# A change to a kernel

A Trainium2 kernel in raw Bass. Each change is traced through the code before it is run; then its result is given, and at the end why.

## The inputs

From the reference program:

~~~python
D_MODEL = 1024
BATCH = 1
SEQ = 512
DEPTH = 2
CHUNK = 64
N_META = 16
Q_BLOCK = 128
EPS = 1e-5
N_A_LAYERS = DEPTH // 2
N_B_LAYERS = DEPTH - N_A_LAYERS
DIFF_HEAD_DIM = 64
DIFF_HEADS = D_MODEL // (2 * DIFF_HEAD_DIM)
DIFF_V_DIM = 2 * DIFF_HEAD_DIM
ROPE_THETA = 500000.0
ROT_DIM = DIFF_HEAD_DIM // 4
MLA_HEADS = D_MODEL // 64
MLA_NOPE = 64
MLA_ROPE = 32
MLA_V = 64
Q_LORA = 3 * D_MODEL // 8
KV_LORA = D_MODEL // 4
MLA_ROPE_THETA = 10000.0
D_FF = 128 * ((8 * D_MODEL // 3 + 127) // 128)
CONV_W = 3
DEPTH_2 = 1
CONV_WIDTH = D_MODEL
CONV_K = 3
HEAD_DIM = 64
N_Q_HEADS = 8
N_KV_HEADS = 2
GQA_GROUP = N_Q_HEADS // N_KV_HEADS
WINDOW = 128
BLOCK = WINDOW
ROPE_THETA_2 = 10000.0
Q_WIDTH = N_Q_HEADS * HEAD_DIM
KV_WIDTH = N_KV_HEADS * HEAD_DIM
D_FF_2 = 2816
FFN_CONV_K = 3
IN_SIZES = (CONV_WIDTH, CONV_WIDTH, CONV_WIDTH, Q_WIDTH, KV_WIDTH, KV_WIDTH, D_MODEL, D_MODEL)
IN_WIDTH = sum(IN_SIZES)
IN_SPLITS = tuple(int(c) for c in np.cumsum(IN_SIZES)[:-1])
def setup_inputs(seed=0):
    out = dict(first_inputs(seed))
    for name, value in second_inputs(seed + 1).items():
        if name != "x":
            out[name + "_2"] = value
    return out
def setup_inputs(seed=0):
    import zlib
    import numpy as np
    out = dict(_drawn_inputs(seed))
    spreads = {}
    factors = {'kv_norm': 8.0,
     'kv_a_norm': 8.0,
     'b_attn_norm': 8.0,
     'b_q_a_norm': 8.0,
     'ffn_conv_b': 7.058,
     'norm_mix_w_2': 2.924,
     'b_attn_out_2': 44.136,
     'sinks_2': 43.346,
     'norm_ffn_w_2': 13.546,
     'ffn_conv_b_2': 18.775,
     'norm_final_w_2': 8.3,
     'b_in_2': 3.637}
    for name, (base, spread) in spreads.items():
        noise = np.random.default_rng([zlib.crc32(name.encode()), seed]).standard_normal(out[name].shape)
        drawn = base * np.exp(spread * noise) if base else spread * noise
        out[name] = __import__('jax').numpy.asarray(drawn.astype(out[name].dtype))
    for name, factor in factors.items():
        out[name] = (out[name] * factor).astype(out[name].dtype)
    return out
~~~

## The kernel

This version passes the check below. Parts that the changes do not touch are left out, as marked.

~~~python
from collections import namedtuple
from contextlib import ExitStack
import numpy as np
import concourse.bass as bass
from concourse import mybir
F32 = mybir.dt.float32
F32R = mybir.dt.float32r
I32 = mybir.dt.int32
ALU = mybir.AluOpType
ACT = mybir.ActivationFunctionType
AX = mybir.AxisListType
P = 128
D = 1024
KD = D // P
META = 16
SEQ = 512
T1 = META + SEQ
T2 = SEQ
T3 = SEQ + 4
CH = T1 // 2
# ... lines 21 to 98 left out
def ring(j):
    return (j + 2 * len([d for d in DOWNS.values() if d.j < j])) % 4
def chunk_slot(d, p, c):
    return (2 * ring(d.j) + 7 * p + c) % 8
def after_down(j):
    return j - KD in [d.j for d in DOWNS.values()]
# ... lines 105 to 141 left out
UNIT_COLS = (528, 400, 272, 144, 128)
HEAD_KEYS = 512 - UNIT_COLS[1]
# ... lines 144 to 162 left out
def wait(eng, semaphore, value):
    if not isinstance(value, int) or value > 0:
        eng.wait_ge(semaphore, value)
def program(nc, x_t, stream, params, positions, out):
    tabs_dram = nc.inline_tensor(rotary_tables(), "rotary_tables").ap()
    consts_dram = nc.inline_tensor(shape_constants(), "shape_constants").ap()
    with ExitStack() as ctx:
# ... lines 170 to 185 left out
        small = sb("small", [P, 128])
# ... lines 187 to 228 left out
        prob_b = [carve(n) for n in UNIT_COLS[:4]] + prob_b
# ... lines 230 to 248 left out
                                                    offset=form_at + n * 4 * 12 * (T1 // 2))
                            for n, part in enumerate(("hi", "lo"))]
        w_flat = w_raw[:, :, :].rearrange("p a n -> p (a n)")
        chunks_hi = w_hi[:, :, :].rearrange("p a (b n) -> p (a b) n", b=2)
        chunks_lo = w_lo[:, :, :].rearrange("p a (b n) -> p (a b) n", b=2)
        at[0] = 0
        y_val = carve(2 * T2).rearrange("p (a t) -> p a t", a=2)
        cc_val = carve(T2)
        cx_val = carve(T2)
        cb_val = carve(T2)
        mix_pad = carve(T2 + 2)
        mix_conv = carve(T2)
        mix_val = carve(T2)
        merged = (mix_val, mix_conv)
        o2 = carve(4 * T2).rearrange("p (g t) -> p g t", g=4)
        at_gates = at[0]
        k2 = carve(2 * T2).rearrange("p (g t) -> p g t", g=2)
        q2 = carve(4 * T2).rearrange("p (g t) -> p g t", g=4)
        vt2 = carve(T2)
        v2 = carve(T2).rearrange("p (b n) -> p b n", b=4)
        prob2 = carve(4 * 256).rearrange("p (i k) -> p i k", i=4)
        pt2 = carve(2 * 512).rearrange("p (b n) -> p b n", b=2)
        cos2 = carve(T2)
        sin2 = carve(T2)
        at_tables2 = at[0]
        swapped2 = carve(T2)
        at[0] = at_gates
        gates = carve(2 * KD * T2).rearrange("p (g t) -> p g t", g=2 * KD)
        at[0] = at_tables2
        ang, turns, red, pos_f = [carve(T2) for _ in range(4)]
        pos_i = turns.bitcast(I32)
        neg_max_b = small[:, 80:90]
        sums_b = small[:, 90:100]
        recips_b = small[:, 100:110]
        neg_max = small[:, 0:8]
        sums = small[:, 8:16]
        recips = small[:, 16:24]
        neg_lam = small[:, 24:25]
        lam_dot = small[:, 26:28]
        lam_exp = small[:, 28:30]
        sub_gain = small[:, 32:33]
        eps = small[:, 33:34]
        gain_c = small[:, 72:80]
        max2 = small[:, 40:44]
        neg2 = small[:, 44:48]
        sink_arg = small[:, 48:52]
        sink_exp = small[:, 52:56]
        sum2 = small[:, 56:60]
        den2 = small[:, 60:64]
        rec2 = small[:, 64:68]
        acc2 = o2[:, 0, :]
        sq2 = o2[:, 1:3, :]
        mean2 = sq[:, 0, 0:T2]
        r2 = sq[:, 1, 0:T2]
        r_c = acc[:, 0:T2]
        ps = ctx.enter_context(nc.psum_tensor("ps", [P, 8, 512], F32))
        flat = ps[:, :, :].rearrange("p b c -> p (b c)")
        x_loaded = [sem(f"x_loaded{i}") for i in range(4)]
        par_loaded = sem("par_loaded")
        cst_loaded = sem("cst_loaded")
        tab_loaded = sem("tab_loaded")
        tab2_loaded = sem("tab2_loaded")
        pos_loaded = sem("pos_loaded")
        raw_loaded = [sem(f"raw_loaded{i}") for i in range(4)]
        hi_ready = sem("hi_ready")
        lo_ready = sem("lo_ready")
        first_hi_done = sem("first_hi_done")
        first_lo_done = sem("first_lo_done")
        half_done = sem("half_done")
# ... lines 318 to 360 left out
        s_done = sem("s_done")
        corner_set = sem("corner_set")
        max_done = sem("max_done")
        exp_done = sem("exp_done")
# ... lines 365 to 417 left out
        form_hi_done = sem("form_hi_done")
        form_ready = sem("form_ready")
        u_copied = sem("u_copied")
        post_step = sem("post_step")
        WHOLE = KD // 2
        HALF = T2 // 2
        HALVES_OF_T = (slice(0, HALF), slice(HALF, T2))
        def last_root(n):
            return ps[:, 7 - 2 * n, 0:HALF]
        def token_half(n):
            return slice(META + n * HALF, META + (n + 1) * HALF)
        def part_result(m, n):
            if n:
                return ps[:, (2 * (m % 2), 2 * (m % 2), 1, 3)[m - WHOLE], (0, 0, HALF, HALF)[m - WHOLE]:][:, 0:HALF]
            return ps[:, (1, 3, 4, 5)[m - WHOLE], 0:HALF]
        def first_bank(hd, p):
            return p % 2 + (2 if isinstance(hd, int) and hd == 0 and p // 2 == 1 else 0)
        def chunks(T):
            return [(0, 0, T2)] if T == T2 else [(0, 0, T // 2), (1, T // 2, T // 2)]
        def result(j, T):
            b = 2 * (j % 2)
            return ps[:, b, 0:T2] if T == T2 else ps[:, b:b + 2, 0:T // 2]
        def cut(ap, T):
            return ap if T == T2 else ap.rearrange("p (c n) -> p c n", c=2)
        def tok(T):
            return slice(T1 - T, T1)
        def pcol(name, i=0):
            return par[:, PAR[name] + i:PAR[name] + i + 1]
        UNITS = 5
        def unit(idx):
            t = 4 - idx
# ... lines 449 to 455 stand in the diff
            return prob[:, slot // 2, slot % 2, :]
        def scores_b(idx):
            at_ = (3 * 512 - HEAD_KEYS, 2 * 512, 4 * 512, 4 * 512 + 272, 4 * 512 + 416)[idx]
            t, nq, _ = unit(idx)
            return flat[0:nq, at_:at_ + META + P * t]
        def transposed_b(idx):
            at_ = (5 * 512, 7 * 512, 5 * 512, 6 * 512, 5 * 512 + 384)[idx]
            return flat[:, at_:at_ + P * (5 - idx)]
        def output_b(h, idx):
            rows = slice(64 * (idx % 2), 64 * (idx % 2) + 64)
            nq = unit(idx)[1]
            bank = (3, 3, 2, 2, 2)[idx] if h + 1 < HEADS_B else (4, 4, 7, 7, 7)[idx]
            return ps[rows, bank, 0:P] if idx < 4 else ps[rows, bank, P:P + nq]
        def group_end(idx):
            return 2 if idx < 2 else 5
        def column_b(h, idx):
            return 5 * (h % 2) + idx
        def rows_b(h):
            return slice(64 * (h % 2), 64 * (h % 2) + 64)
        def rope_rows_b(h):
            return slice(0, ROPE) if h % 2 else slice(NOPE, QB)
        def piece_end(piece):
            if closes_half(piece):
                return half_done, J_P + half_of(piece) + 1
            n = PIECES.index(piece)
            return piece_done, len([p for p in PIECES[:n + 1] if not closes_half(p)])
        def pieces_until(kind, n):
            return PIECES.index((kind, n)) + 1
        def used_at(d, p, c):
            if c == C_A22:
# ... lines 486 to 551 left out
        def _(pool):
# ... lines 553 to 567 left out
            def lo_chunk(d, p, c):
# ... lines 569 to 571 left out
                src, slot = chunk_source(d, p, c), chunk_slot(d, p, c)
                for n in range(0, CHUNK, CHUNK // 2):
                    cols = slice(n, n + CHUNK // 2)
                    last = nc.gpsimd.tensor_tensor(chunks_lo[:, slot, cols], src[:, cols],
                                                   chunks_hi[:, slot, cols].bitcast(F32), ALU.subtract)
                last.then_inc(*((lo_ready, 2) if c == C_A22 else (chunk_lo, 1)))
            def first_lo_part():
                for n in range(LO_CUTS):
                    if n == 0:
                        pool.wait_ge(first_hi_done, 1)
                    elif n == LO_CUTS // 2:
# ... lines 583 to 593 left out
            for d in DOWNS.values():
# ... lines 595 to 612 left out
        def _(pe):
# ... lines 614 to 694 left out
            def product(d, p, c, q0=0, q1=4):
# ... lines 696 to 712 left out
                out_ap, slot = ps[:, bank, 0:d.T // 2], chunk_slot(d, p, c)
                for q in range(q0, q1):
# ... lines 715 to 720 left out
                    wh, wl = chunks_hi[:, slot, q * P:q * P + P], chunks_lo[:, slot, q * P:q * P + P]
# ... lines 722 to 734 left out
            def ffn(j, tl, x0, g0, T, norm, Tn=None, layer=0):
                Tn = Tn or T
                for n, g in enumerate(GROUPS):
# ... lines 738 to 742 left out
                    elif norm == N_F2 and n == len(GROUPS) - 1:
# ... lines 744 to 754 left out
            def last_tiles(j, tl, blocks):
                for n in range(2):
                    for m in range(WHOLE, KD):
                        if n == 0:
                            pe.wait_ge(lo_ready, j + m + 1)
                        elif m < WHOLE + 2:
# ... lines 761 to 809 left out
            def piece_a(hd, p, summed=None):
# ... lines 811 to 815 left out
                    pe.wait_ge(chunk_taken, 6 * hd + p - 1)
                if p == 0 and summed is not None:
                    pe.wait_ge(ln_done, N_SUB + summed + 1)
                for k in range(KD):
                    b = KD * m + k
                    if not c and (k == 0 or b % 6 == 0):
                        pe.wait_ge(lo_ready, J_A + 4 * hd + b // 6 + 1)
                    last = passes(ps[:, bank, 0:CH], J_A + b // 6, b % 6, x_hi, x_lo, k,
                                  slice(c * CH, c * CH + CH), k == 0, k == KD - 1)
                    if c and (b % 6 == 5):
                        last.then_inc(half_done, 1)
                if p < 5:
                    last.then_inc(chunk_done, 1)
            def raise_clock():
                for _ in range(15):
                    nc.tensor.matmul(ps[:, 5, 0:P], ones[:, :], ones[:, :], start=True, stop=True)
            def first_keys(k):
                if k < 6:
                    pe.wait_ge(*((first_lo_done, k // 2 + 1) if k < 2 * (LO_CUTS - 1) else (lo_ready, J_A + 1)))
                else:
                    pe.wait_ge(lo_ready, J_A + 2)
                pe.wait_ge(x_ready, X_A + k + 1)
                for c in range(2):
                    last = passes(ps[:, c, 0:CH], J_A + k // 6, k % 6, x_hi, x_lo, k,
                                  slice(c * CH, c * CH + CH), k == 0, k == KD - 1)
                    if k == KD - 1:
                        last.then_inc(chunk_done, 1)
                if k == 5:
                    pe.wait_ge(lo_ready, J_A + 1)
                    last.then_inc(half_done, 1)
            def scores(hd, turn, idx):
# ... lines 847 to 853 stand in the diff
                    q = q_buf[rows, turn % 2, q0:q0 + P]
                    nk = META + P * t
                    for k0, k1 in ((0, nk),) if idx else ((0, CH), (CH, nk)):
                        last = nc.tensor.matmul(flat[:, b + k0:b + k1], q, k_buf[rows, turn % 2, k0:k1],
                                                start=True, stop=True)
                last.then_inc(s_done, 1)
            def transposes(hd, turn, idx):
                t, nq, _ = unit(idx)
                u = 5 * hd + idx
                pb = prob_of(prob_slot(turn, idx))
                pe.wait_ge(a_ready, u + 1)
                wait(pe, pt_ready, u)
                if idx == 0:
                    pe.wait_ge(v_ready, hd + 1)
                    wait(pe, o_taken, u)
                for b in range(t):
                    last = nc.tensor.transpose(ps[:, 6, b * P:b * P + nq],
                                               pb[0:nq, META + b * P:META + b * P + P], ident[0:nq, 0:nq])
                bank, c = (6, t * P) if t < 4 else (7, 0)
                last = nc.tensor.transpose(ps[:, bank, c:c + P], pb[:, 0:P], ident)
                last.then_inc(t_done, 1)
            def values(hd, turn, idx):
                t, nq, _ = unit(idx)
                u = 5 * hd + idx
                up, par_ = (turn + idx) % 2, turn % 2
                pe.wait_ge(pt_ready, u + 1)
                wait(pe, o_taken, u)
                o = ps[:, 7, P:P + nq]
                for b in range(t):
                    nc.tensor.matmul(o, v_tok[:, par_, b * P:b * P + P], pt[:, up, b * P:b * P + nq],
                                     start=b == 0, stop=False)
                nc.tensor.matmul(o, v_meta[:, par_, 0:P], pt_meta[:, up, 0:nq],
                                 start=t == 0, stop=True).then_inc(pv_done, 1)
            def value_transposes(hd, par_):
# ... lines 888 to 890 left out
                for b in range(4):
                    nc.tensor.transpose(ps[:, 6, b * P:b * P + P], vt_buf[:, META + b * P:META + b * P + P], ident)
                nc.tensor.transpose(ps[:, 7, 0:P], vt_buf[:, 0:P], ident).then_inc(vt_done, 1)
            def value_group(n):
                b, c = divmod(n, 2)
                t0, nt = (META + P * b, P) if b < 4 else (0, META)
# ... lines 897 to 907 left out
            def piece_b(piece):
# ... lines 909 to 913 left out
                for c in range(2):
                    for k in range(n):
                        last = passes(ps[:, c, 0:CH], j, b0 + k, x_hi, x_lo, k0 + k, slice(c * CH, c * CH + CH),
                                      k == 0, k == n - 1)
                last.then_inc(piece_end(piece)[0], 1)
            def scores_of_b(h, idx):
# ... lines 920 to 930 left out
                for k0, k1 in ((HEAD_KEYS, META + P * t), (0, HEAD_KEYS)) if idx == 0 else ((0, META + P * t),):
# ... lines 932 to 936 left out
            def transposes_b(h, idx):
# ... lines 938 to 940 left out
                for b in range(t):
                    nc.tensor.transpose(dst[:, b * P:b * P + P], pb[:, META + b * P:META + b * P + P], ident)
# ... lines 943 to 958 left out
            def head_b(h):
# ... lines 960 to 964 left out
                    fills = [lambda: output_blocks(0, 0, 0, 5)]
                elif h == HEADS_B - 2:
                    fills = [lambda: output_blocks(0, 1, 0, 6)]
                elif not more:
                    fills = [lambda: (output_blocks(0, 0, 5), output_blocks(0, 1, 6)), lambda: output_blocks(1, 0, 0, 6)]
                fills += [None] * (2 - len(fills))
                transposes_b(h, 0), transposes_b(h, 1)
                if more:
                    scores_of_b(h + 1, 0), scores_of_b(h + 1, 1)
                else:
                    pe.wait_ge(o_taken_b, 5 * h)
                if fills[0]:
                    fills[0]()
                if more:
                    for idx in range(2, 5):
                        scores_of_b(h + 1, idx)
                for idx in range(2, 5):
                    transposes_b(h, idx)
                values_of_b(h, 0, 1).then_inc(pv_done_b, 2)
                if fills[1]:
                    fills[1]()
                values_of_b(h, 2, 3)
                values_of_b(h, 4).then_inc(pv_done_b, 3)
                if not more:
                    output_blocks(1, 1, 0, 6)
            def sub_sum(n, par_, bank0=0, pieces=0):
                pe.wait_ge(r_ready, N_SUB + n)
                norm_sum(SQ[N_SUB] + n + 1, T1, sq[:, par_, :], sq_ready, bank0, pieces)
            def wo_blocks(m, n, b0, b1):
                pair_blocks(J_WO, TL_WO, m, n, KD, g_hi, g_lo, T1, (g_ready, G_WO), b0, b1)
# ... lines 995 to 1004 stand in the diff
                    step(values, idx)
                    if idx == 3:
                        piece_a(hd + 1, 4)
                if sums:
                    sub_sum(hd - 1, 1 - par_, 0, 6 * hd + 11)
# ... lines 1010 to 1025 stand in the diff
                transposes(hd, par_, 4)
                wo_blocks(0, 0, 6, 7), wo_blocks(0, 1, 6, 7)
                values(hd, par_, 4)
                pe.wait_ge(exp_done, 5 * HEADS_A)
                pe.wait_ge(r_ready, N_SUB + HEADS_A - 1)
                wo_blocks(1, 0, 0, 3)
                sub_sum(HEADS_A - 1, 1, 4)
                wo_blocks(1, 0, 3, 6), wo_blocks(1, 1, 0, 6)
            pe.wait_ge(consts_set, 1)
            raise_clock()
            first_sum(0), first_sum(1)
            first_keys(0), first_keys(1)
            for k in range(2, 6):
                first_sum(k)
            first_keys(2), first_keys(3)
            first_sum(6), first_sum(7)
            for k in range(4, KD):
                first_keys(k)
            for p in range(2, 5):
                piece_a(0, p)
            scores(0, 0, 0)
            piece_a(0, 5)
            pe.wait_ge(blocks_clear, 1)
            pe.wait_ge(cst_loaded, 16)
            value_transposes(0, 0)
            head_a(0, 0, sums=False, before=False)
            head_a(1, 1, before=False)
            with pe.Fori(0, (HEADS_A - 4) // 2) as i:
                for n in range(2):
                    head_a(2 * i + 2 + n, n)
            head_a(HEADS_A - 2, 0)
# ... lines 1057 to 1149 left out
        def _(dve):
# ... lines 1151 to 1195 left out
            def last_residual2(j):
# ... lines 1197 to 1211 left out
                for m in range(WHOLE):
                    dve.wait_ge(half_done, j + m + 1)
                    V.tensor_tensor(h[:, m, META:T1], result(j + m, T2), h[:, m, META:T1], ALU.add).then_inc(tile_taken, 1)
# ... lines 1215 to 1230 left out
            def weight_sum(d, p, c):
# ... lines 1232 to 1240 left out
                elif c == C_S2:
                    dve.wait_ge(sum_step, steps + 1)
                    V.tensor_tensor(s2, a11, s1, ALU.subtract).then_inc(sum_step, 1)
                elif c == C_S4:
# ... lines 1245 to 1252 left out
            def sum_low(d, p, c):
                slot = chunk_slot(d, p, c)
                dve.wait_ge(*hi_at(d, p, c))
                V.tensor_tensor(chunks_lo[:, slot, :], chunk_source(d, p, c), chunks_hi[:, slot, :].bitcast(F32),
# ... lines 1257 to 1358 left out
            def last_residual1(j, tl, T):
# ... lines 1360 to 1367 left out
                for m in range(KD):
# ... lines 1369 to 1374 left out
                    V.scalar_tensor_tensor(x_lo[:, m, 0:T2], h[:, m, META:T1], gain_c[:, m:m + 1],
# ... lines 1376 to 1395 left out
            def ffn(j, tl, layer, g0, T, norm, norm_next, gain=None, x0=0, Tn=None):
# ... lines 1397 to 1399 left out
                for n, g in enumerate(GROUPS):
# ... lines 1401 to 1415 left out
                    elif layer == 1:
# ... lines 1417 to 1428 left out
                    elif n < len(GROUPS) - 1:
                        residual(j, tl, Tn)
                    elif layer == 1:
                        dve.wait_ge(tab2_made, 2)
                        V.tensor_scalar(sin2, sin2, cst[:, 3 * P + 1:3 * P + 2], None, ALU.mult).then_inc(ang_step, 1)
                        last_residual1(j, tl, Tn)
                    else:
                        residual(j, tl, T, norm_next, gain, x0)
                    j, tl = j + KD, tl + KD
            def rotate(rows, cols, dst, steps):
                V.tensor_tensor(swapped[rows, cols], swapped[rows, cols], sin_r[rows, cols], ALU.mult).then_inc(rot_step, 1)
                dve.wait_ge(rot_step, steps + 1)
                V.tensor_tensor(dst, dst, swapped[rows, cols], ALU.add).then_inc(qk_ready, 1)
            def piece_a(hd, par_, p):
                m, c = divmod(p, 2)
                cols = slice(c * CH, c * CH + CH)
                if p < 5:
                    dve.wait_ge(chunk_done, 5 * hd + p + 1)
                else:
                    dve.wait_ge(half_done, J_A + 4 * hd + 4)
                src = ps[:, first_bank(hd, p), 0:CH]
                if m == 2:
                    V.tensor_tensor(vt_buf[:, cols], src, r[:, cols], ALU.mult).then_inc(chunk_taken, 1)
                    return
                dst = (k_buf, q_buf)[m]
                if not c:
                    wait(dve, qk_ready, 2 * hd + m)
                V.tensor_tensor(dst[:, par_, cols], src, cos_r[:, cols], ALU.mult).then_inc(rot_step, 1)
                V.stream_shuffle(swapped[:, cols], src, SWAP8).then_inc(chunk_taken, 1)
                if c:
                    dve.wait_ge(chunk_taken, 6 * hd + p + 1)
                    dve.wait_ge(rot_step, 6 * hd + 3 * m + 2)
                    rotate(slice(0, P), slice(0, T1), dst[:, par_, :], 6 * hd + 3 * m + 2)
            def maximum(hd, turn, idx):
                t, nq, _ = unit(idx)
                slot, nk = prob_slot(turn, idx), META + P * t
                b = s_base(idx, 0)
                dve.wait_ge(s_done, 5 * hd + idx + 1)
                both = flat[:, 1024:3072].rearrange("p (m c) -> p m c", m=2)[:, :, b % 1024:]
                if t:
                    V.memset(both[0:64, :, nk - 64:nk], NEG).then_inc(corner_set, 1)
                    dve.wait_ge(corner_set, 4 * hd + idx + 1)
                V.tensor_reduce(neg_max[0:nq, slot:slot + 2], both[0:nq, :, 0:nk], AX.X, ALU.max,
                                negate=True).then_inc(max_done, 1)
            def combine(hd, turn, idx):
                t, nq, _ = unit(idx)
                u, slot, nk = 5 * hd + idx, prob_slot(turn, idx), META + P * t
                dve.wait_ge(exp_done, u + 1)
                rec = recips[0:nq, slot:slot + 2]
                V.reciprocal(rec, sums[0:nq, slot:slot + 2]).then_inc(comb_step, 1)
                dve.wait_ge(comb_step, 3 * u + 1)
                p0, p1 = prob_of(slot)[0:nq, 0:nk], prob_of(slot + 1)[0:nq, 0:nk]
                V.tensor_scalar(rec[:, 1:2], rec[:, 1:2], neg_lam[0:nq, :], None, ALU.mult).then_inc(comb_step, 1)
                dve.wait_ge(comb_step, 3 * u + 2)
                V.tensor_scalar(p1, p1, rec[:, 1:2], None, ALU.mult).then_inc(comb_step, 1)
                dve.wait_ge(comb_step, 3 * u + 3)
                V.scalar_tensor_tensor(p0, p0, rec[:, 0:1], p1, ALU.mult, ALU.add).then_inc(a_ready, 1)
            def take_output(hd, turn, idx):
                t, nq, q0 = unit(idx)
                dve.wait_ge(pv_done, 5 * hd + idx + 1)
                V.tensor_copy(o_buf[:, hd, q0:q0 + nq], ps[:, 7, P:P + nq]).then_inc(o_taken, 1)
            def maximum_b(h, idx):
                t, nq, _ = unit(idx)
                s, c = scores_b(idx), column_b(h, idx)
                dve.wait_ge(s_done_b, 5 * h + group_end(idx))
                if t:
                    V.memset(s[0:64, META + P * t - 64:], NEG).then_inc(corner_set_b, 1)
                    dve.wait_ge(corner_set_b, 4 * h + idx + 1)
                V.tensor_reduce(neg_max_b[0:nq, c:c + 1], s, AX.X, ALU.max, negate=True).then_inc(max_done_b, 1)
            def scale_b(h, units):
                c = column_b(h, units[0])
                dve.wait_ge(exp_done_b, 5 * h + units[-1] + 1)
                V.reciprocal(recips_b[:, c:c + len(units)], sums_b[:, c:c + len(units)]).then_inc(rec_done_b, 1)
                dve.wait_ge(rec_done_b, 2 * h + (2 if units[0] else 1))
                for idx in units:
                    t, nq, _ = unit(idx)
                    p, c = prob_b[idx][0:nq, 0:META + P * t], column_b(h, idx)
# ... lines 1506 to 1513 left out
            def rotate_begin(g):
                src = ps[:, 0:2, 0:CH]
# ... lines 1516 to 1524 left out
                V.tensor_tensor(rot_b, rot_b, swapped[:, :], ALU.add).then_inc(rope_summed, 1)
            def head_b(h):
                more = h + 1 < HEADS_B
                if h:
                    for idx in range(2, 5):
                        take_output_b(h - 1, idx)
                scale_b(h, (2, 3, 4))
                if more:
                    maximum_b(h + 1, 0), maximum_b(h + 1, 1)
                if h % 4 == 2 and h + 2 < HEADS_B:
                    rotate_end((h + 2) // 4)
                if h % 2 and 2 < h < HEADS_B - 1:
                    output_parts((h - 3) // 2)
                if h == HEADS_B - 2:
                    output_parts(PAIRS - 2)
                if more:
                    scale_b(h + 1, (0, 1))
                    for idx in range(2, 5):
                        maximum_b(h + 1, idx)
                take_output_b(h, 0), take_output_b(h, 1)
                if h % 4 == 1 and h + 3 < HEADS_B:
                    rotate_begin((h + 3) // 4)
            def sub_scale(n):
                dve.wait_ge(r_ready, N_SUB + n + 1)
                V.scalar_tensor_tensor(o_buf[:, n, :], o_buf[:, n, :], sub_gain, acc[:, :],
                                       ALU.mult, ALU.mult).then_inc(sub_step, 1)
            def sub_hi(n):
                dve.wait_ge(sub_step, n + 1)
                V.tensor_copy(g_hi[:, n, :], o_buf[:, n, :]).then_inc(gh_done, 1)
            def sub_lo(n):
                dve.wait_ge(gh_done, G_WO + n + 1)
                V.tensor_tensor(g_lo[:, n, :], o_buf[:, n, :], g_hi[:, n, :].bitcast(F32),
                                ALU.subtract).then_inc(g_ready, 1)
            def head_a(hd, par_, norms=True):
                for idx in range(4):
                    maximum(hd, par_, idx + 1)
                    if norms and idx < 3:
                        (sub_scale, sub_hi, sub_lo)[idx](hd - 2)
                    combine(hd, par_, idx + 1)
                    piece_a(hd + 1, 1 - par_, idx)
                    take_output(hd, par_, idx)
                piece_a(hd + 1, 1 - par_, 4)
                maximum(hd + 1, 1 - par_, 0)
                piece_a(hd + 1, 1 - par_, 5)
                take_output(hd, par_, 4)
                combine(hd + 1, 1 - par_, 0)
            def last_head_a():
                hd, par_ = HEADS_A - 1, 1
                maximum(hd, par_, 1)
                sub_scale(hd - 2)
                combine(hd, par_, 1)
                maximum(hd, par_, 2)
                take_output(hd, par_, 0)
                sub_hi(hd - 2), sub_lo(hd - 2)
                combine(hd, par_, 2)
                maximum(hd, par_, 3)
                take_output(hd, par_, 1)
                sub_scale(hd - 1)
                combine(hd, par_, 3)
                maximum(hd, par_, 4)
                take_output(hd, par_, 2)
                sub_hi(hd - 1)
                combine(hd, par_, 4)
                sub_lo(hd - 1)
                take_output(hd, par_, 3), take_output(hd, par_, 4)
                dve.wait_ge(o_taken, 5 * HEADS_A)
                sub_scale(hd), sub_hi(hd), sub_lo(hd)
            V.memset(ones[:, :], 1.0)
            V.memset(eps, EPS).then_inc(consts_set, 1)
            V.memset(acc[:, :], 0.0).then_inc(acc_step, 1)
            dve.wait_ge(par_loaded, 16)
            V.tensor_tensor(gain_c, par[:, PAR["final_norm"]:PAR["final_norm"] + KD],
                            par[:, PAR["norm_mix"]:PAR["norm_mix"] + KD], ALU.mult).then_inc(gain_c_made, 1)
            dve.wait_ge(gain_c_made, 1)
            for m in range(4):
                dve.wait_ge(x_loaded[m // 2], 16)
                scaled_operand(m, "a_attn_norm", X_A, T1)
            for m in range(4, KD):
                dve.wait_ge(xh_done, X_A + m + 1)
                V.scalar_tensor_tensor(x_lo[:, m, :], h[:, m, :], pcol("a_attn_norm", m), x_hi[:, m, :].bitcast(F32),
                                       ALU.mult, ALU.subtract).then_inc(x_ready, 1)
            lam = par[:, PAR["lam"]:PAR["lam"] + 256].rearrange("p (a b d) -> p a b d", a=2, b=2)
            prod = swapped[:, 0:128].rearrange("p (a d) -> p a d", a=2)
            V.tensor_tensor(prod, lam[:, :, 0, :], lam[:, :, 1, :], ALU.mult).then_inc(lam_step, 1)
            dve.wait_ge(lam_step, 1)
            V.tensor_reduce(lam_dot, prod, AX.X, ALU.add).then_inc(lam_step, 1)
            V.tensor_scalar(sub_gain, pcol("a_sub"), 1.0 - LAM_INIT, None, ALU.mult).then_inc(lam_step, 1)
            dve.wait_ge(tab_loaded, 32)
            dve.wait_ge(r_ready, N_A + 1)
            V.tensor_tensor(cos_r, cos_t, r[:, :], ALU.mult).then_inc(tabs_made, 1)
            V.tensor_tensor(sin_r, sin_t, r[:, :], ALU.mult).then_inc(tabs_made, 1)
            dve.wait_ge(tabs_made, 2)
            dve.wait_ge(lam_step, 3)
            for p in range(5):
# ... lines 1619 to 1622 left out
            maximum(0, 0, 0)
# ... lines 1624 to 1689 left out
            for buf in (k_b, q_b):
                for slot in (1, 3):
                    V.memset(buf[ROPE:NOPE, slot, :], 0.0)
# ... lines 1693 to 1761 left out
            def window_scores(u):
# ... lines 1763 to 1766 left out
                s = flat[:, 2048:3072].rearrange("p (i k) -> p i k", i=4)[:, :, k0:]
# ... lines 1768 to 1770 left out
                V.tensor_reduce(max2, prob2[:, :, k0:], AX.X, ALU.max).then_inc(max2_step, 1)
# ... lines 1772 to 1794 left out
            for m in range(TILES_C + 1):
# ... lines 1796 to 1807 left out
                if 2 <= m < 2 + KD:
                    hm = h[:, m - 2, META:T1]
# ... lines 1810 to 1848 left out
        def _(act):
# ... lines 1850 to 1906 left out
            def inverse_rms(norm, features, T, dst, bank0=6, mean=None):
# ... lines 1908 to 1913 left out
                A.activation(cut(dst[:, 0:T], T), src, ACT.Ln, bias=eps, scale=1.0 / features).then_inc(ln_done, 1)
                act.wait_ge(ln_done, norm + 1)
                A.activation(dst[:, 0:T], dst[:, 0:T], ACT.Exp, scale=-0.5).then_inc(r_ready, 1)
            def residual(j, tl, T, norm=None):
# ... lines 1918 to 1924 left out
                else:
                    for m in range(WHOLE):
                        hi_part(j + m + 3)
                        square(h[:, m, tok(T)], m, SQ[norm], (tile_taken, tl + m + 1), (acc_step, ACC[norm] + m), T)
                        if m < 2:
                            A.activation(h[:, m, META:T1], h[:, m, META:T1], ACT.Copy,
# ... lines 1931 to 1943 left out
            def last_rms(n):
                cols = HALVES_OF_T[n]
                act.wait_ge(ss_ready, N_FIN2 + 1 + n)
                A.activation(r[:, cols], ps[:, 6, cols], ACT.Ln, bias=eps, scale=1.0 / D).then_inc(ln_done, 1)
# ... lines 1948 to 1950 left out
            def last_residual1(j, tl):
                for m in range(KD):
                    hi_part(j + m + 3)
                    act.wait_ge(tile_taken, tl + m + 1)
                    A.activation(x_hi[:, m, 0:T2], h[:, m, META:T1], ACT.Copy, scale=gain_c[:, m:m + 1]
                                 ).then_inc(xh_done, 1)
                    act.wait_ge(acc_step, ACC[N_FIN1] + max(2 * m, 2))
                    hm = h[:, m, META:T1]
                    A.activation(sq[:, m % 2, 0:T2], hm, ACT.Square).then_inc(sq_ready, 1)
                    A.activation(sq2[:, m % 2, :], hm, ACT.Square, scale=pcol("final_norm", m)).then_inc(sq_ready, 1)
            def ffn(j, tl, layer, T, norm, norm_next, Tn=None):
                f, pair0, Tn = 0, FF * layer, Tn or T
                for n, g in enumerate(GROUPS):
# ... lines 1964 to 1967 left out
                    def convolved(q, i=0, between=None):
# ... lines 1969 to 1971 left out
                        A.activation(conv[:, 0:Tn], a_pad[:, T - Tn:T], ACT.Identity,
                                     bias=par[:, bass.ds(b + 2 * i, 1)],
# ... lines 1974 to 1979 left out
                    with act.Fori(0, g // 2 - (1 if d else 0)) as i:
                        for q in range(2):
                            hi_part(j + 2 * q + 3, i)
                            convolved(q, i)
                            hi_part(j + 2 * q + 4, i)
                    if d:
                        hi_part(d.j - 1)
                        convolved(g - 2)
                        hi_chunk(d, 0, C_A11), hi_chunk(d, 0, C_S1)
                        hi_chunk(d, 0, C_S2), hi_chunk(d, 0, C_A12)
                        convolved(g - 1, 0, lambda: (hi_chunk(d, 0, C_S3), hi_chunk(d, 0, C_S4)))
                    j, tl, f = j + 2 * g, tl + 2 * g, f + g
                    if layer == 0 and n == len(GROUPS) - 1:
                        act.wait_ge(half_done, DOWNS[0, 1].j + KD)
                        act.dma_start(cos_t, tabs_dram[2]).then_inc(tab2_loaded, 16)
                        act.dma_start(sin_t, tabs_dram[3]).then_inc(tab2_loaded, 16)
                    if layer == 1 and n == len(GROUPS) - 1:
                        act.wait_ge(half_done, DOWNS[1, 1].j + KD)
                        act.wait_ge(ang_step, 18)
                        A.activation(sin2, red, ACT.Sin).then_inc(tab2_made, 1)
                        A.activation(cos2, pos_f, ACT.Sin).then_inc(tab2_made, 1)
                    if n == len(GROUPS) - 1:
                        log_exp_tables()
                    if d:
                        down(d, pair0 + f + layer + 1)
                    elif layer == 1 and n == len(GROUPS) - 1:
                        last_residual1(j, tl)
                    else:
                        residual(j, tl, Tn, norm_next if n == len(GROUPS) - 1 else None)
                    j, tl = j + KD, tl + KD
            def exps(hd, turn, idx):
                t, nq, _ = unit(idx)
                u, slot, nk = 5 * hd + idx, prob_slot(turn, idx), META + P * t
                act.wait_ge(max_done, u + 1)
                wait(act, t_done, u - 1)
                for m in range(2):
                    b, c = s_base(idx, m), slot + m
                    last = A.activation(prob_of(c)[0:nq, 0:nk], flat[0:nq, b:b + nk], ACT.Exp,
                                        bias=neg_max[0:nq, c:c + 1], accum_out=sums[0:nq, c:c + 1])
                last.then_inc(exp_done, 1)
            def take_transposed(hd, turn, idx):
                t, nq, _ = unit(idx)
                u, up = 5 * hd + idx, (turn + idx) % 2
                act.wait_ge(t_done, u + 1)
                wait(act, pv_done, u - 1)
                if t:
                    A.activation(pt[:, up, 0:t * P], ps[:, 6, 0:t * P], ACT.Copy)
                bank, c = (6, t * P) if t < 4 else (7, 0)
                A.activation(pt_meta[0:META, up, 0:nq], ps[0:META, bank, c:c + nq], ACT.Copy).then_inc(pt_ready, 1)
            def take_values(hd, par_):
                act.wait_ge(vt_done, hd + 1)
                A.activation(v_tok[:, par_, :], ps[:, 6, :], ACT.Copy)
                A.activation(v_meta[0:META, par_, :], ps[0:META, 7, 0:P], ACT.Copy).then_inc(v_ready, 1)
            def sub_square(n, par_):
                square(o_buf[:, n, :], par_, 0, (o_taken, 5 * n + 5), (ss_ready, N_SUB + n - 1), T1)
            def sub_rms(n, bank0=0):
                wait(act, sub_step, n)
                inverse_rms(N_SUB + n, P, T1, acc, bank0)
            def head_a(hd, par_, j, i=0):
                sums = not isinstance(hd, int) or hd
                for idx in range(5):
                    if idx == 4:
                        take_transposed(hd, par_, idx)
                        exps(hd + 1, 1 - par_, 0)
                    else:
                        exps(hd, par_, idx + 1)
                        take_transposed(hd, par_, idx)
                    if sums and idx == 0:
                        sub_square(hd - 1, 1 - par_)
                    if idx != 1:
                        hi_part(j + 3 + (0, None, 1, 2, 3)[idx], i, 8)
                take_values(hd + 1, 1 - par_)
                if isinstance(hd, int) and hd == HEADS_A - 2:
                    sub_square(hd, par_)
                if sums:
# ... lines 2055 to 2064 left out
            def take_group(n):
                b, c = divmod(n, 2)
                nt = P if b < 4 else META
# ... lines 2068 to 2072 left out
            def take_piece(piece):
# ... lines 2074 to 2077 left out
                for h in (2 * p, 2 * p + 1):
                    last = A.activation(cut(buf[rows_b(h), h % 4, :], T1), ps[rows_b(h), 0:2, 0:CH], ACT.Copy,
# ... lines 2080 to 2086 left out
            def exps_b(h, idx):
# ... lines 2088 to 2091 left out
                A.activation(prob_b[idx][0:nq, 0:s.shape[1]], s, ACT.Exp, bias=neg_max_b[0:nq, c:c + 1],
                             accum_out=sums_b[0:nq, c:c + 1]).then_inc(exp_done_b, 1)
# ... lines 2094 to 2102 left out
            def head_b(h):
# ... lines 2104 to 2124 left out
                elif h < 4:
                    hi_part(J_P + 2 + h)
                elif h % 2 == 0 and h < 14:
# ... lines 2128 to 2218 left out
            for m in range(TILES_C):
# ... lines 2220 to 2223 left out
                for u in range(8):
# ... lines 2225 to 2229 left out
                    if m == unit2_at(u) + 1:
                        k0 = 0 if u % 4 else P
                        act.wait_ge(max2_step, 4 * u + 4)
                        for i in range(4):
                            last = A.activation(prob2[:, i, k0:], prob2[:, i, k0:], ACT.Exp, bias=neg2[:, i:i + 1],
                                                accum_out=sum2[:, i:i + 1])
# ... lines 2236 to 2249 left out
                elif m == 1:
                    dst = vt2
                elif m < 6:
                    dst = q2[:, m - 2, :]
                elif jj < KD:
# ... lines 2255 to 2261 left out
                A.activation(dst, y_val[:, m % 2, :], func, bias=pcol("b_in", m)).then_inc(y_ready, 1)
# ... lines 2263 to 2309 left out
    for hd in range(HEADS_A):
# ... lines 2311 to 2338 left out
def parameters(i):
# ... lines 2340 to 2345 left out
    values = {
# ... lines 2347 to 2357 left out
    return np.concatenate([values[name] for name, _ in PAR_SIZES], axis=1)
# ... lines 2359 to 2378 left out
~~~

## The check

Each version is built for the chip and then run in the instruction-level simulator with its race detector on. The run must end, and the outputs must be finite and agree with the reference within bounds. A version can fail by a data race, a semaphore race, a deadlock, NaN or inf, wrong values, a read of memory that it has not written, or a refusal by the build. The simulator fills memory that was never written with NaN and refuses most reads of bytes that still belong to an earlier tile.

## Change 1, to the kernel above

~~~diff
--- before.py
+++ after.py
@@ -449,7 +449,7 @@
             nq = P if t else META
             return t, nq, (META + P * (t - 1) if t else 0)
         def s_base(idx, m):
-            return (2 + 2 * m) * 512 + 512 - (0 if idx else CH)
+            return (2 + 2 * m) * 512 + (512 - CH, 512, 0, UNIT_COLS[2], UNIT_COLS[2] + UNIT_COLS[3])[idx]
         def prob_slot(turn, idx):
             return 2 * ((turn + idx) % 2)
         def prob_of(slot):
@@ -847,7 +847,9 @@
                 t, nq, q0 = unit(idx)
                 if idx == 0:
                     pe.wait_ge(qk_ready, 2 * hd + 2)
-                wait(pe, exp_done, 5 * hd + idx)
+                    wait(pe, exp_done, 5 * hd)
+                elif idx == 1:
+                    pe.wait_ge(exp_done, 5 * hd + 1)
                 for m in range(2):
                     rows = slice(64 * m, 64 * m + 64)
                     b = s_base(idx, m)
@@ -995,10 +997,10 @@
             def head_a(hd, par_, sums=True, before=True):
                 def step(f, idx):
                     f(hd, par_, idx)
+                for idx in range(1, 5):
+                    step(scores, idx)
                 for idx in range(5):
-                    if idx < 4:
-                        step(scores, idx + 1)
-                    else:
+                    if idx == 4:
                         scores(hd + 1, 1 - par_, 0)
                     step(transposes, idx)
                     piece_a(hd + 1, (0, 1, 2, 3, 5)[idx], hd - 2 if before else None)
@@ -1010,16 +1012,18 @@
                 value_transposes(hd + 1, 1 - par_)
             def last_head_a():
                 hd, par_ = HEADS_A - 1, 1
-                scores(hd, par_, 1), transposes(hd, par_, 0)
+                for idx in range(1, 5):
+                    scores(hd, par_, idx)
+                transposes(hd, par_, 0)
                 sub_sum(HEADS_A - 2, 0)
-                scores(hd, par_, 2), values(hd, par_, 0)
+                values(hd, par_, 0)
                 transposes(hd, par_, 1)
                 pe.wait_ge(ln_done, N_SUB + HEADS_A - 1)
                 wo_blocks(0, 0, 0, 5)
-                scores(hd, par_, 3), values(hd, par_, 1)
+                values(hd, par_, 1)
                 transposes(hd, par_, 2)
                 wo_blocks(0, 1, 0, 5)
-                scores(hd, par_, 4), values(hd, par_, 2)
+                values(hd, par_, 2)
                 transposes(hd, par_, 3)
                 wo_blocks(0, 0, 5, 6), wo_blocks(0, 1, 5, 6)
                 values(hd, par_, 3)
~~~

### Trace

1. The diff, hunk by hunk.
 - `s_base` puts the score tiles of units 0 to 4 at offsets 248, 512, 0, 272, 416 past 1024 (m = 0) or 2048 (m = 1). These are PSUM banks 2 to 5.
 - `scores` keeps `qk_ready` and `exp_done >= 5*hd` for idx 0, waits `exp_done >= 5*hd + 1` for idx 1, and has no `exp_done` wait for idx 2, 3, 4.
 - `head_a` on PE issues scores 1 to 4 before the loop; scores of the next head's unit 0 stay at idx 4.
 - `last_head_a` on PE issues scores 1 to 4 first, then `transposes(hd, par_, 0)`, and drops the interleaved score calls.

2. Extents, with CH = 264 and nk = 528, 400, 272, 144, 16. For m = 0: unit 0 takes 1272..1800 (bank 2 from column 248, bank 3 to 264). Unit 1 takes 1536..1936, bank 3. Unit 2 takes 1024..1296, bank 2 columns 0..272. Unit 3 takes 1296..1440, bank 2 columns 272..416. Unit 4 takes 1440..1456, bank 2 columns 416..432. For m = 1 the same lies in banks 4 and 5. Units 1 to 4 share no bytes. Unit 0 splits at 264, and 1272 + 264 = 1536 is the bank edge; every other matmul stays in one bank. All are legal outputs.

3. The reader's view: `both = flat[:, 1024:3072]...[:, :, b % 1024:]`. The values b % 1024 are 248, 512, 0, 272, 416. The memset on `nk - 64:nk` and the reduce on `0:nk` hit the right tile in each half. `exps` uses `b:b + nk` with the same base. Values agree.

4. Can scores 1 to 4 overwrite unit 0's scores before they are read? Unit 1 waits `exp_done >= 5*hd + 1`, which is the exp of unit 0. Units 2, 3 and 4 follow on PE in program order. For hd = 0 the value is 1, for hd = 3 it is 16, for hd = 7 it is 36. The old readers are finished. The next head's unit 0 waits `5*(hd+1)`, all five exps. Closed.

5. Does the lost wait expose `neg_max`, reused every second unit? In the ordinary DVE head, `maximum(idx + 1)` follows `combine(idx)`, which waits `exp_done >= u + 1`. In `last_head_a`, maximum 2 follows combine 1, maximum 3 follows combine 2, maximum 4 follows combine 3. Every earlier exp has read its column. These same waits keep DVE's maximum 3 off bank 2 while ACT's exp of unit 2 reads it. Closed by `combine`.

6. Could there be a cycle? PE's first wait in a head is still the exp of unit 0, reached after `maximum(hd, 0)` at the end of the previous DVE head. The later score waits are removed, and the transposes still wait `a_ready`. Units 1 to 4 need only q and k, complete at `qk_ready >= 2*hd + 2`. `s_done` still counts in unit order, so every `s_done >= 5*hd + idx + 1` means the same unit. No cycle and no ambiguous count appears.

7. Other PSUM users in the loop: `piece_a` writes bank p % 2, so 0 or 1 for hd >= 1. For head 0, pieces 2 and 3 use banks 2 and 3 before `scores(0, 0, 0)`, which needs both q and k taken. The transposes use 6 and 7, and `sub_sum` defaults to bank 0. In the last head, `wo_blocks(1, ...)` and `sub_sum(..., 4)` stand behind `exp_done >= 5 * HEADS_A`. The banks of `wo_blocks(0, ...)` are set in left-out lines. Nothing printed collides here.

8. Banks 2 and 4 now hold units 2, 3 and 4 together. What holds DVE's maximum of unit 2 away while PE still writes units 3 and 4? The Trainium skill's page on PSUM says two engines on one bank and quadrant collide even at disjoint columns, and that guarding must be by bank. The wait in `maximum` is only `s_done >= 5*hd + 3`, met when unit 2 is written; scores 3 and 4 come after that increment.

9. Ordinary head, hd = 3. DVE runs maximum 1 (banks 3 and 5, while PE may write banks 2 and 4: apart), combine 1, then `piece_a(4, ., 0)`, which waits `chunk_done >= 21`. PE attaches that increment to a matmul of `piece_a(4, 0)`, issued after all scores of head 3. The PSUM page states that matmuls complete in program order, so scores 3 and 4 have landed before DVE reaches maximum 2. Head 0's DVE call lies in left-out lines, but `head_a` has this form. Closed for these heads.

10. Last head, hd = 7. DVE runs `maximum(hd, par_, 1)`, `sub_scale(5)`, `combine(hd, par_, 1)`, then `maximum(hd, par_, 2)`. There is no `piece_a`, and `take_output(hd, par_, 0)`, with `pv_done >= 36`, comes after maximum 2. The waits before the access:
 - `s_done >= 37`: unit 1 only.
 - `r_ready >= N_SUB + 6`: the root for n = 5, whose `sub_sum` PE ran in head 6.
 - `exp_done >= 37`: the exp of unit 1, needing `max_done >= 37` and `t_done >= 35`, the latter from head 6.
 - `s_done >= 38`: unit 2 written.
 None implies that unit 3 or 4 is written. In the earlier version every score unit waited for the preceding exp, so PE could not write the next unit during this maximum. That edge is gone.

11. The unordered pairs are the memset at bank 2 columns 208..272 and the reduce over 0..272 against unit 3 at 272..416 and unit 4 at 416..432, with the same in bank 4. Partitions overlap too. Could ACT supply the edge? Its last-head lines are left out. `exps` itself supplies none, and in the ordinary ACT head `exps(hd, par_, idx + 1)` precedes `take_transposed(hd, par_, idx)`, so a wait on this head's transposes would come later. In time, PE probably finishes units 3 and 4 while DVE and ACT handle unit 1, so an actual overlap is unlikely; the missing order is structural.

12. Does B-head code treat this arrangement differently? `maximum_b` waits `5 * h + group_end(idx)`, with 5 for idx >= 2, so it waits for all three tiles sharing bank 4. `maximum` has no such group value; only ordinary heads replace it, through `chunk_done`.

13. Weighing: addresses, values, counts and progress hold. The one fault found is in the last A head, DVE's maximum of unit 2 in banks 2 and 4 against PE's score writes of units 3 and 4. The forecast is a data race of the PSUM bank kind, with doubt because the ACT lines are left out and the bytes are disjoint.

Verdict before the run: it fails with a data race (chance of passing: 42 in 100).

### Result

The version failed with a data race.

~~~text
PsumBankConflict: PSUM bank conflict (core 0): DVE WRITE(ps) and the earlier PE WRITE(ps) both use PSUM bank 2, partitions 0-31, and nothing orders them: the earlier instruction is PE instruction #1540 and engine DVE is only synchronized with PE instructions through #1537.
Prior Instruction I-2538 :  PE Matmult out=[dt.float32@ps_set+1440:[[4096, 128], [1, 16]]] in=[dt.float32@scratch_set+528:[[15680, 64], [1, 16]], dt.float32@scratch_set+1584:[[15680, 64], [1, 128]]] start_tensor_calc=True stop_tensor_calc=True tile_size=(64, 128) tile_position=(0, 0) 
Current Instruction I-15427 : DVE Memset wait:S[s_done]>=38 out=[dt.float32@ps_set+1232:[[4096, 64], [1024, 2], [1, 64]]] mode=Const constant=4048155338  update:S[corner_set]++1
~~~

## Trying a fix

Steps 10 and 11 found this. DVE's Memset at 1232 is unit 2's in head 7, `s_done` at 38 covers PE only through #1537, and #1540 writes unit 4 at 1440 in bank 2. `maximum` must wait for units 2, 3 and 4 together.

~~~diff
--- before.py
+++ after.py
@@ -1468,5 +1468,5 @@
                 slot, nk = prob_slot(turn, idx), META + P * t
                 b = s_base(idx, 0)
-                dve.wait_ge(s_done, 5 * hd + idx + 1)
+                dve.wait_ge(s_done, 5 * hd + (idx + 1 if idx < 2 else 5))
                 both = flat[:, 1024:3072].rearrange("p (m c) -> p m c", m=2)[:, :, b % 1024:]
                 if t:
~~~

For units 2 to 4 the count becomes 40 in head 7, after PE's last score write to banks 2 and 4. ACT's exps inherit the order through `max_done`. Units 0 and 1 keep their counts. PE reaches scores 3 and 4 needing only unit 0's exp, so no cycle follows. All increments come from PE in order. The remaining risk is a second conflict in left-out lines, such as `pair_blocks`. Chance of passing: 90 in 100.

The patched version passed the check.

The run confirms that waiting for 40 in head 7 removes the conflict, and that no left-out line, `pair_blocks` included, trips the check; the patched version was not run on a chip. The patch cures the fault. It gives up only the overlap of unit 2's maximum with PE's writes to its own banks, and keeps the early scores. In ordinary heads `chunk_done` already gave this order. No other printed place needs mending.

## Why change 1 failed

The deciding rule, from the message and the Trainium skill's page on PSUM, is order per bank and quadrant, even at disjoint columns. The same `s_done` wait in `maximum` was enough in the first kernel: `wait(pe, exp_done, 5 * hd + idx)` held unit 3 until unit 2's exp, hence until its maximum, and unit 4 until unit 3's exp.

On a chip an actual overlap raises PSUM_COLLISION and may lose the memset. DVE first waits for unit 1's exp while PE issues units 3 and 4 with no wait, so overlap looks unlikely; not run.

The trace in hindsight. The forecast was right. Step 10 decided it: its counts recompute, and so do the columns in step 11.

The result settles the doubt of steps 11 and 13 about left-out ACT lines: they bring DVE no later order with PE. Steps 7 and 9 left the banks of `wo_blocks(0, ...)` and head 0's DVE call to unprinted lines; the pass of the patched version shows no conflict there. Step 12 pointed at the kind of group wait that the patched version gives `maximum`.

To carry over. When score tiles are packed into one PSUM bank and the producer's per-tile waits are removed, check that each access by another engine to that bank and quadrant is ordered with every write of the producer there, by one wait or a chain of waits; waiting for the last tile in the bank is one way. Check the peeled last iteration separately, since waits that the loop body gave by accident may be absent there.
